# A change to a kernel

A Trainium2 kernel in Tile. Each change is traced through the code before it is run; then its result is given, and at the end why.

## The inputs

From the reference program:

~~~python
D_MODEL = 1024
BATCH = 1
SEQ = 2048
DEPTH = 1
PLE_DIM = 256
D_MIX = D_MODEL
W_GRP = D_MIX // 4
N_HEADS_GRP = 4
HEAD_DIM = W_GRP // N_HEADS_GRP
GMLP_CHUNK = 128
RGLRU_CONV = 4
RGLRU_C = 8.0
HGRN_CHUNK = 64
POOL_WINDOWS = (2, 4, 8, 16)
D_FF = 2816
FFN_CONV = 3
EPS = 1e-6
COLS_A = 2 * W_GRP
COLS_B = 2 * W_GRP
COLS_C = 4 * W_GRP
COLS_D = W_GRP
OFF_B = COLS_A
OFF_C = OFF_B + COLS_B
OFF_D = OFF_C + COLS_C
D_PROJ = OFF_D + COLS_D
kernel_name = "hymba_style_gmlp_rglru_hgrn2_pool_hybrid"
~~~

The reference program's inputs, by name, type and shape:

~~~text
x: float32 [1, 2048, 1024]
p: float32 [1, 1, 2048, 256]
norm1_g: float32 [1, 1024]
w_in: float32 [1, 1024, 2304]
a_ln_g: float32 [1, 256]
a_ln_b: float32 [1, 256]
a_ws: float32 [1, 4, 128, 128]
a_bs: float32 [1, 4, 128]
b_conv_w: float32 [1, 4, 256]
b_conv_b: float32 [1, 256]
b_wa: float32 [1, 4, 64, 64]
b_ba: float32 [1, 256]
b_wx: float32 [1, 4, 64, 64]
b_bx: float32 [1, 256]
b_lam: float32 [1, 256]
c_lb: float32 [1, 256]
c_norm_g: float32 [1, 64]
d_w: float32 [1, 4, 64, 64]
d_scale: float32 [1, 256]
w_out: float32 [1, 1024, 1024]
norm2_g: float32 [1, 1024]
w_up: float32 [1, 1024, 5632]
ffn_conv_w: float32 [1, 3, 5632]
ffn_conv_b: float32 [1, 5632]
w_down: float32 [1, 2816, 1024]
norm3_g: float32 [1, 1024]
w_pe: float32 [1, 256, 1024]
w_pg: float32 [1, 1024, 1024]
final_g: float32 [1024]
~~~

## The kernel

This version passes the check below. Parts that the changes do not touch are left out, as marked.

~~~python
import itertools
from contextlib import ExitStack
from types import SimpleNamespace
import numpy as np
import concourse.bass as bass
import concourse.tile as tile
from concourse import mybir
from concourse.masks import make_identity
from concourse._compat import with_exitstack
F32 = mybir.dt.float32
F32R = mybir.dt.float32r
BF16 = mybir.dt.bfloat16
# ... lines 13 to 16 left out
P = 128
D = 1024
KD = 8
C = 512
NT = 4
FF = 2816
NJ = FF // P
EPS = 1e-6
ZCOL = dict(f0=1280, f1=1408, q0=1024, q1=1152, xb0=512, xb1=640, d0=2048, d1=2176,
            gb0=768, gb1=896, g0=1792, g1=1920, u0=0, u1=128)
ZB = list(ZCOL)
W_Z = {n: i for i, n in enumerate(ZB)}
W_IV = 14
W_OUT = W_IV + 4
W_UP = W_OUT + 8
W_DN = W_UP + 2 * NJ
W_PG = W_DN + NJ
W_PE = W_PG + 8
W_ALL = W_PE + 2
CN = {}
_n = 0
for _name, _w in (("g1", 8), ("g2", 8), ("g3", 8), ("cw", 8), ("cb", 2), ("ba", 2), ("bx", 2), ("lam", 2),
                  ("clb", 2), ("cng", 1), ("ds", 2), ("lg", 2), ("lb", 2), ("fg", 8), ("fw", 132), ("fb", 44)):
# ... lines 40 to 45 stand in the diff
    V, S, G, T = nc.vector, nc.scalar, nc.gpsimd, nc.tensor
    NCH = x.shape[0]
    cst = ctx.enter_context(tc.tile_pool(name="cst", bufs=1))
    wp = ctx.enter_context(tc.tile_pool(name="wp", bufs=2))
    sm = ctx.enter_context(tc.tile_pool(name="sm", bufs=2))
    pm = ctx.enter_context(tc.tile_pool(name="pm", bufs=2, space=PSUM))
# ... lines 52 to 58 stand in the diff
    make_identity(nc, ident)
    mhalf = cst.tile([P, 16], F32, tag="mhalf", name="mhalf")
    G.memset(mhalf, -0.5)
    ones = cst.tile([P, P], F32, tag="ones", name="ones")
    V.memset(ones, 1.0)
    onesr = cst.tile([P, P], F32R, tag="onesr", name="onesr")
    V.tensor_copy(onesr, ones)
    def cc(name, i=0, n=1):
        return col[:, CN[name] + i:CN[name] + i + n]
    ctx.enter_context(tc.manual_schedule(engines={nc.tensor.engine}))
    order = []
    for c in range(NCH):
        order += [W_Z[n] for n in ("f0", "f1", "q0", "q1")] + [W_IV + i for i in range(4)]
        order += [W_Z[n] for n in ("xb0", "xb1", "d0")]
        order += [W_Z[n] for n in (("d1", "gb0") if c else ("gb0", "d1"))]
# ... lines 74 to 97 stand in the diff
    def w_tile(dt=F32R, name="wh"):
        return wp.tile([P, D], dt, tag=name, name=name, bufs=4)
    def w_hl(raw, parts=1, eng=None):
        hi, lo = w_tile(name="wh"), w_tile(name="wl")
        w = D // parts
        for i in range(parts):
            S.activation(hi[:, i * w:(i + 1) * w], raw[:, i * w:(i + 1) * w], AF.Copy)
        for i in range(parts):
            sl = slice(i * w, (i + 1) * w)
            (eng or V).tensor_tensor(lo[:, sl], raw[:, sl], hi[:, sl].bitcast(F32), op=ALU.subtract)
        return hi, lo
    def w_up(g, v):
        H = D // 2
        a11, a12, a21, a22 = g[:, :H], g[:, H:], v[:, :H], v[:, H:]
        x1 = w_hl(g)
        sa = hks[1].tile([P, D], F32, tag="sw", name="sa", bufs=1)
        s2, s1 = sa[:, :H], sa[:, H:]
        V.tensor_tensor(s1, a21, a22, op=ALU.add)
        V.tensor_tensor(s2, s1, a11, op=ALU.subtract)
        x2 = w_hl(sa)
        V.tensor_tensor(s2, a12, s2, op=ALU.subtract)
        V.tensor_tensor(s1, a11, a21, op=ALU.subtract)
        hl = [hks[1].tile([P, H], F32R, tag=t, name=t, bufs=1) for t in ("w5h", "w5l")]
        S.activation(hl[0], a22, AF.Copy)
        V.tensor_tensor(hl[1], a22, hl[0].bitcast(F32), op=ALU.subtract)
        x3 = w_hl(sa)
        def part(x, i):
# ... lines 125 to 135 stand in the diff
        wpos[1] += 1
    def w_load_to(n):
        while wpos[0] < len(order) and wpos[0] < n:
            w_load()
    def w_ahead(eng=None):
        def ready():
# ... lines 142 to 154 stand in the diff
    def w_take(expect):
        wpos[2] += 1
        i, hi, lo = wq.pop(0)
        assert i == expect, (i, expect)
        return hi, lo
    def hkt(name):
        return hks[0].tile([P, C], F32R, tag="hk", name=name)
    def split(src, name, eng=None, mk=None):
        mk = mk or hkt
        hi = mk(name + "h")
        S.activation(hi, src, AF.Copy)
        lo = mk(name + "l")
        (eng or G).tensor_tensor(lo, src, hi.bitcast(F32), op=ALU.subtract)
        return hi, lo
    def block_k(ps, w, hT, k, terms=((1, 0), (0, 1), (0, 0))):
        ks = slice(k * P, (k + 1) * P)
        for i, (a, b) in enumerate(terms):
            T.matmul(ps, w[a][:, ks], hT[k][b], start=(k == 0 and i == 0), stop=(k == KD - 1 and i == 2))
    def block(wi, hT):
        wh, wl = w_next(wi)
        ps = pm.tile([P, C], F32, tag="mm", name="mm")
        for k in range(KD):
# ... lines 177 to 183 stand in the diff
                f, l = first and k == 0, last and k == 1
                sl = slice(i * P, (i + 1) * P)
                if tokens:
                    wsl = slice(k * C, (k + 1) * C)
                    T.matmul(acc[i], al[:, sl], wh[:, wsl], start=f, stop=False)
                    T.matmul(acc[i], ah[:, sl], wl[:, wsl], start=False, stop=False)
                    T.matmul(acc[i], ah[:, sl], wh[:, wsl], start=False, stop=l)
                else:
                    wsl = slice(k * C + i * P, k * C + (i + 1) * P)
                    T.matmul(acc[i][:, ts], wl[:, wsl], ah, start=f, stop=False)
                    T.matmul(acc[i][:, ts], wh[:, wsl], al, start=False, stop=False)
                    T.matmul(acc[i][:, ts], wh[:, wsl], ah, start=False, stop=l)
    def acc4(n=NT):
        return [pa.tile([P, C], F32, tag="acc", name="acc") for _ in range(n)]
    def acc2():
        return [pm.tile([P, C], F32, tag="mm", name="mm") for _ in range(2)]
    banks = itertools.cycle((0, 0, 0, 0, 1, 1, 0, 0, 0, 0, 1, 1))
# ... lines 201 to 206 stand in the diff
    def n_sq(N, xb, pool=False):
        sq = N.tmp() if N.n else N.sum
        if pool:
            G.tensor_tensor(sq, xb, xb, op=ALU.mult)
        else:
            S.activation(sq, xb, AF.Square)
        if N.n:
            V.tensor_tensor(N.sum, N.sum, sq, op=ALU.add)
        N.n += 1
    def n_split(N, eng=None):
        N.hls = split(N.sum, "ns", eng, N.hl)
    def n_ss(N, whole=False, eng=None):
        nt = N.sums[0].shape[1] // P
        ps = px.tile([P, C], F32, tag="mx", name="mx")
        ms = sm.tile([P, nt], F32, tag="ms", name="ms")
        if N.hls:
            for i, t in enumerate(N.hls):
                T.matmul(ps, onesr, t, start=(i == 0), stop=(i == 1))
            dg = N.tmp().rearrange("p (a b) -> p a b", a=nt)
            V.tensor_tensor(dg, ps.rearrange("p (a b) -> p a b", a=nt),
                            ident.unsqueeze(1).broadcast_to([P, nt, P]), op=ALU.mult)
            V.tensor_reduce(ms, dg, axis=mybir.AxisListType.X, op=ALU.add)
            V.tensor_scalar(ms, ms, 1.0 / D, EPS, op0=ALU.mult, op1=ALU.add)
        else:
            for i in range(nt):
                for t in N.sums:
                    T.matmul(ps[:, i:i + 1], t[:, i * P:(i + 1) * P], ones[:, 0:1], start=(t is N.sums[0]),
                             stop=(t is N.sums[-1]))
            V.tensor_scalar(ms, ps[:, :nt], 1.0 / D, EPS, op0=ALU.mult, op1=ALU.add)
        N.r = sm.tile([P, nt], F32, tag=N.rtag, name="rs", bufs=NCH if N.rtag == "rx" else 2)
        G.tensor_tensor(N.r, ms, mhalf[:, :nt], op=ALU.pow)
        if not N.late:
            n_diag(N, whole, eng)
    def n_diag(N, whole=False, eng=None, tag="r"):
        r = N.r
        nt = r.shape[1]
        sh = [P, nt, P]
        def diag(t, e, dt):
            d = N.diag(dt)[:, :nt * P].rearrange("p (a b) -> p a b", a=nt)
            e.tensor_tensor(d, ident.unsqueeze(1).broadcast_to(sh), t.unsqueeze(2).broadcast_to(sh), op=ALU.mult)
            return d.rearrange("p a b -> p (a b)")
        if whole:
            N.d = [(ones, diag(r, V, F32))]
            return
        rh = sm.tile([P, nt], F32R, tag=tag + "h", name="rh")
        V.tensor_copy(rh, r)
        rl = sm.tile([P, nt], F32, tag=tag + "l", name="rl")
        V.tensor_tensor(rl, r, rh.bitcast(F32), op=ALU.subtract)
        N.d = [(onesr, diag(rh.bitcast(F32), V, F32R)), (onesr, diag(rl, eng or G, F32R))]
    def n_rb(N, psum=False):
        n = N.d[0][1].shape[1]
        ps = px.tile([P, C], F32, tag="mx", name="mx")[:, :n]
        for i, (o, d) in enumerate(N.d):
            T.matmul(ps, o, d, start=(i == 0), stop=(i == len(N.d) - 1))
        N.rb = ps
# ... lines 262 to 267 stand in the diff
        return a
    def n_out(N, xb, gname, k, hkt=None, eng=None):
        return split(n_gain(N, xb, gname, k), "hT", eng, hkt)
    def gained(ps, g, name):
        hi = hkt(name + "h")
        S.activation(hi, ps, AF.Identity, scale=g)
        lo = hkt(name + "l")
# ... lines 275 to 284 stand in the diff
            for i in range(4):
                t = xp.tile([P, 2, C], F32, tag="x", name="x")
                nc.sync.dma_start(t, src[c, :, 2 * i:2 * i + 2])
                xs += [t[:, 0], t[:, 1]]
            return xs
        xs0 = []
        for k in range(KD):
            if k % 2 == 0:
                t = xp.tile([P, 2, C], F32, tag="x", name="x")
            xs0.append(t[:, k % 2])
# ... lines 295 to 323 left out
        def mt(tag, name=None, shape=None, bufs=1, dt=F32):
            return m1.tile(shape or [P, 2, C], dt, tag=tag, name=name or tag, bufs=bufs)
        def half(name, shape=None, dt=F32):
            return m1.tile(shape or [P, C], dt, tag="half", name=name, bufs=3)
        def hs(h):
            return slice(h * 64, (h + 1) * 64)
        def n_new1(tag="qk"):
            sr = mt("s4", "nl", [P, 2, 16 + C])
            ta = mt("s2", "na", [P, 2, 16 + C])
            tb = mt(tag, "nb")
# ... lines 334 to 341 left out
        def c_f(st, fb, ps=None):
# ... lines 343 to 351 left out
        def c_q(st, fb, ps=None):
# ... lines 353 to 384 left out
                ps = px.tile([P, 8, 64], F32, tag="mx", name="mx")
# ... lines 386 to 419 left out
            ps = px.tile([P, C], F32, tag="mx", name="mx")
# ... lines 421 to 428 left out
                ps = pa.tile([P, 2, 2, P], F32, tag="acc", name="acc")
# ... lines 430 to 433 left out
        def c_kv(st):
            st.s = []
            for i in range(2):
                pkv = pa.tile([P, 2, 2, P], F32, tag="acc", name="acc")
# ... lines 438 to 441 left out
                for n in range(2):
                    cur = sidx[0]
# ... lines 444 to 450 left out
        def c_o(st):
# ... lines 452 to 454 left out
                pso = pa.tile([P, 2, 2, P], F32, tag="acc", name="acc")
# ... lines 456 to 466 left out
            for i in range(2):
# ... lines 468 to 479 left out
                V.tensor_reduce(ssq[:, i * 8:(i + 1) * 8], osq.rearrange("p n (h v) -> p (n h) v", v=64),
                                axis=mybir.AxisListType.X, op=ALU.add)
# ... lines 482 to 498 left out
                pst = px.tile([P, C], F32, tag="mx", name="mx")
# ... lines 500 to 518 left out
                ps = px.tile([P, 2, P], F32, tag="mx", name="mx")
# ... lines 520 to 526 left out
            ps = px.tile([P, NT, P], F32, tag="mx", name="mx")
# ... lines 528 to 569 left out
        def xor(name):
            return xp.tile([P, C], F32R, tag="xo", name=name, bufs=4)
# ... lines 572 to 600 left out
                ps = px.tile([P, C], F32, tag="mx", name="mx")
# ... lines 602 to 604 left out
                ps = pa.tile([P, C], F32, tag="acc", name="acc")
# ... lines 606 to 635 left out
        def d_in(st, fb):
# ... lines 637 to 650 left out
            lo, up = hs(0), hs(1)
# ... lines 652 to 655 left out
            first = half("first", [P, 2, 16]) if st.c == 0 else None
# ... lines 657 to 668 left out
                ps = pa.tile([P, C], F32, tag="acc", name="acc")
                bdmm(ps, 4 + fb, st.ps[fb])
                st.mix[6 + fb] = gained(ps, cc("ds", fb), "mx")
        with tc.manual_schedule(engines={nc.vector.engine, nc.scalar.engine}):
# ... lines 673 to 686 left out
            psf = [pa.tile([P, C], F32, tag="acc", name="acc") for _ in range(2)]
# ... lines 688 to 696 left out
            def kk(i):
# ... lines 698 to 724 left out
            psq.append(block(W_Z["q1"], u1))
            st = SimpleNamespace(c=0, h1=h1, mix=[None] * 8, gg=[])
# ... lines 727 to 733 left out
            c_q(st, 1, zs[3])
            V.tensor_copy(msk, mf)
            for h in range(4):
                G.affine_select(out=ws[:, h, :], in_=ws[:, h, :], pattern=[[1, P]], compare_op=ALU.is_ge, fill=0.0,
                                base=0, channel_multiplier=-1)
        bds = [c1.tile([P, 6 * P], F32R, tag=t, name=t) for t in ("bdh", "bdl")]
        S.activation(bds[0], bdr, AF.Copy)
# ... lines 741 to 747 stand in the diff
                for fb in range(2):
                    c_f(st, fb)
                n_ss(NX[c - 1])
                for fb in range(2):
                    c_q(st, fb)
            rest = iter([lambda i=i: c_level(st, i) for i in range(7)])
            blocks = [lambda kp=kp: iv(st, kp) for kp in range(4)]
            blocks += [lambda: b_conv(st, 0), lambda: b_conv(st, 1), lambda: d_in(st, 0)]
            for i, blk in enumerate(blocks):
                blk()
                if c or i > 1:
                    next(rest)()
# ... lines 760 to 785 left out
            more = c + 1 < NCH
            if more:
                xs = load1(x, c + 1)
# ... lines 789 to 801 left out
            NX.append(n_new(lambda: sm.tile([P, C], F32, tag="xsum", name="xsum", bufs=1), None, lambda: half("xsq"), None))
            NX[c].rtag, NX[c].late = "rx", True
            for hf in range(2):
                acc = acc4() if hf == 0 else acc2() + acc4(2)
                for i, kp in enumerate((3, 1, 2, 0)):
                    moving(acc, W_OUT + hf * 4 + kp, st.mix[2 * kp:2 * kp + 2], kp == 3, kp == 0)
                    if steps:
                        steps.pop(0)()
                for i in range(4):
                    k = hf * 4 + i
                    xo = xp.tile([P, C], F32, tag="xo", name="xo", bufs=4)
                    nc.sync.dma_start(xo, x[c, :, k])
                    V.tensor_tensor(xo, xo, acc[i], op=ALU.add)
                    nc.sync.dma_start(x1d[c, :, k], xo)
                    n_sq(NX[c], xo)
    with ExitStack() as st:
        c2 = st.enter_context(tc.tile_pool(name="c2", bufs=1, reuse_waits="tile"))
        hks.append(c2)
        st.enter_context(tc.manual_schedule(engines={nc.sync.engine}))
        NP = NCH // 2
# ... lines 822 to 837 stand in the diff
            lo = mk(name + "l", dt=F32R)
            (eng or V).tensor_tensor(lo, src, hi.bitcast(F32), op=ALU.subtract)
            return hi, lo
# ... lines 841 to 891 stand in the diff
        def prod(ps, w, h, first, last):
            for kb in range(4):
                ks = slice(kb * P, (kb + 1) * P)
                for n, (a, b) in enumerate(((1, 0), (0, 1), (0, 0))):
                    T.matmul(ps, w[a][:, ks], h[kb][b], start=(first and kb == 0 and n == 0),
# ... lines 897 to 902 stand in the diff
            for e in range(2):
                rows.append(At("cr", (P, 2 + 2 * C)))
            cg, cv = rows
            lt, rt = slice(2, 2 + C), slice(2 + C, 2 + 2 * C)
            def halo(r, e, after):
                with tc.issue_after(after.ins):
                    S.activation(r[:, :2], hal[:, 2 * j + e], AF.Copy)
            a = pm.tile([P, C], F32, tag="mm", name="mm")
            prod(a, w["A11"], ops["B11"], True, False)
            halo(cg, 0, S.activation(cg[:, lt], a, AF.Copy))
            if pend:
                pend()
            b = acc1()
            prod(b, w["A12"], ops["B21"], True, True)
            V.tensor_tensor(cg[:, lt], cg[:, lt], b, op=ALU.add)
            prod(a, w["S2"], ops["T2"], False, False)
            S.activation(cg[:, rt], a, AF.Copy)
            e = acc1()
            prod(e, w["S1"], ops["T1"], True, False)
            prod(a, w["S3"], ops["T3"], False, True)
            halo(cv, 1, S.activation(cv[:, lt], a, AF.Copy))
            V.tensor_tensor(cv[:, rt], cv[:, lt], e, op=ALU.add)
            c = acc1()
            prod(c, w["A22"], ops["T4"], True, True)
            V.tensor_tensor(cv[:, lt], cv[:, lt], c, op=ALU.add)
            def conv(r, e):
                ch = j + e * NJ
                w0, w1, w2 = (cc("fw", t * 44 + ch) for t in range(3))
                if pr + 1 < NP:
                    G.tensor_copy(hal[:, 2 * j + e], r[:, 2 * C:])
                y = At("y", (P, 2 * C))
                S.activation(y, r[:, 2:], AF.Identity, bias=cc("fb", ch), scale=w2)
                V.scalar_tensor_tensor(y, r[:, 1:1 + 2 * C], w1, y, op0=ALU.mult, op1=ALU.add)
                V.scalar_tensor_tensor(y, r[:, 0:2 * C], w0, y, op0=ALU.mult, op1=ALU.add)
                return y
            yv = conv(cv, 1)
            def finish():
                prod(e, w["S4"], ops["B22"], False, True)
                V.tensor_tensor(cg[:, rt], cg[:, rt], e, op=ALU.add)
# ... lines 942 to 980 stand in the diff
                V.scalar_tensor_tensor(a[:, e], X.xs[2 * kp + e], cc("g3", 2 * kp + e), X.N.rb, op0=ALU.mult, op1=ALU.mult)
            return halves(hl2(a, mk, name="h3"))
        def gate(xv, t, pe, sq):
            V.scalar_tensor_tensor(t, t, 1.0, pe, op0=ALU.add, op1=ALU.mult)
# ... lines 985 to 1079 stand in the diff
            ts = slice(ti * 256, ti * 256 + 256)
            sums = [NF.sum[:, ts]]
            NT_ = SimpleNamespace(sums=sums, hls=None, rbt=NF.rbt, diag=NF.diag, rtag="rs", late=False)
            def sq(xv):
                t = NF.tmp()[:, ts]
                S.activation(t, xv, AF.Square)
                if ti and i == 3:
                    sums.append(t)
                else:
                    V.tensor_tensor(sums[0], sums[0], t, op=ALU.add)
            for i in range(4):
                for k in range(KD):
                    sl = slice(i * P, (i + 1) * P)
                    for j, (a, b) in enumerate(((1, 0), (0, 1), (0, 0))):
                        T.matmul(acc[i][:, ts], wt[k][a][:, sl], h3[k][b][:, ts], start=(k == 0 and j == 0),
                                 stop=(k == KD - 1 and j == 2))
                t = tt("tg")[:, ts]
                S.activation(t, acc[i][:, ts], AF.Tanh, scale=0.5)
                gate(X.xs[4 + i][:, ts], t, pe[i][:, ts], sq)
# ... lines 1099 to 1103 left out
                if ti and i == 2:
                    fin(X, N0, range(2, 4), slice(0, 256))
            if ti == 0:
                N0 = NT_
        N = NT_
        n_ss(N, True)
        n_rb(N, True)
        fin(X, N, range(4), ts)
def layout(x, p, norm1_g, w_in, a_ln_g, a_ln_b, a_ws, a_bs, b_conv_w, b_conv_b, b_wa, b_ba, b_wx, b_bx, b_lam, c_lb,
           c_norm_g, d_w, d_scale, w_out, norm2_g, w_up, ffn_conv_w, ffn_conv_b, w_down, norm3_g, w_pe, w_pg, final_g):
    A = lambda t: np.asarray(t)
    x = A(x)[0]
    SEQ = x.shape[0]
    w_in, w_out, w_up, w_down, w_pe, w_pg = (A(t)[0] for t in (w_in, w_out, w_up, w_down, w_pe, w_pg))
    def blk(w, c0):
        return w.reshape(KD, P, -1)[:, :, c0:c0 + P].transpose(1, 0, 2).reshape(P, D)
    def mov(w, kp, c0):
        return w.reshape(-1, P, w.shape[1])[2 * kp:2 * kp + 2, :, c0:c0 + C].transpose(1, 0, 2).reshape(P, D)
    iv = np.concatenate([w_in[:, 1536:1792], w_in[:, 256:512]], axis=1)
    t = [blk(w_in, ZCOL[n]) for n in ZB]
# ... lines 1124 to 1130 stand in the diff
    def cl(v):
        return A(v).reshape(-1, P).T
    cols = np.concatenate([cl(norm1_g), cl(norm2_g), cl(norm3_g), cl(b_conv_w), cl(b_conv_b), cl(b_ba), cl(b_bx),
                           cl(b_lam), cl(c_lb), cl(np.concatenate([A(c_norm_g)[0]] * 2)), cl(d_scale), cl(a_ln_g),
                           cl(a_ln_b), cl(final_g),
                           cl(ffn_conv_w), cl(ffn_conv_b)], axis=1)
    bd = np.zeros((P, 6, P), x.dtype)
    for i, w in enumerate((b_wa, b_wx, d_w)):
        for h in range(4):
            o = 64 * (h % 2)
            bd[o:o + 64, 2 * i + h // 2, o:o + 64] = A(w)[0, h]
    wsT = A(a_ws)[0].transpose(2, 0, 1)
    bsr = np.repeat(A(a_bs)[0].reshape(2, 2, P), 64, axis=1).transpose(1, 0, 2)
    s = np.arange(P)[:, None]
    masks = np.zeros((P, 7, 64), np.float32)
    for lv in range(7):
        B = 1 << lv
        t0 = np.arange(64)
# ... lines 1149 to 1159 left out
def kernel(**inputs):
# ... lines 1161 to 1165 left out
    for name in _INS:
        a = lay[name]
        arrays[f"in_{name}_dram"] = a
        args.append(nc.dram_tensor(f"in_{name}_dram", a.shape, mybir.dt.from_np(a.dtype), kind="ExternalInput").ap())
    shape = lay["x"].shape
# ... lines 1171 to 1176 left out
~~~

## The check

Each version is built for the chip and then run in the instruction-level simulator with its race detector on. The run must end, and the outputs must be finite and agree with the reference within bounds. A version can fail by a data race, a semaphore race, a deadlock, NaN or inf, wrong values, a read of memory that it has not written, or a refusal by the build. The simulator fills memory that was never written with NaN and refuses most reads of bytes that still belong to an earlier tile. Tile gives a tile its slot at its first write; tiles of one tag take their slots in the order in which the code first writes them, while other ready work may be reordered; a deadlock over slots is found when the kernel is built.

## Change 1, to the kernel above

~~~diff
--- before.py
+++ after.py
@@ -40,6 +40,9 @@
     CN[_name] = _n
     _n += _w
 NCOL = _n
+NK = NJ // 2
+AB11, AB12, AB22, AB21, AT2, AT1 = range(6)
+DOWN = ("P1", "P6", "P7", "P5", "P3", "P4", "P2", "P2")
 @with_exitstack
 def trunk(ctx: ExitStack, tc: tile.TileContext, x, pT, wpk, cols, bd, wsT, bsr, masks, invd, out):
     nc = tc.nc
@@ -52,7 +55,7 @@
     pa = ctx.enter_context(tc.tile_pool(name="pa", bufs=4, space=PSUM))
     px = ctx.enter_context(tc.tile_pool(name="px", bufs=2, space=PSUM))
     x1d = tc.dram_tile([NCH, P, KD, C], F32, name="x1d")
-    actd = tc.dram_tile([NCH // 2, NJ, P, 2, C], F32, name="actd")
+    actd = tc.dram_tile([NK, P, 6, NCH // 2, C], F32, name="actd")
     ppd = tc.dram_tile([NCH, KD, P, C], F32, name="ppd")
     col = cst.tile([P, NCOL], F32, tag="col", name="col")
     ident = cst.tile([P, P], F32, tag="ident", name="ident")
@@ -74,24 +77,51 @@
         order += [W_Z[n] for n in ("gb1", "g0", "g1", "u0", "u1")]
         order += [W_OUT + hf * 4 + kp for hf in range(2) for kp in (3, 1, 2, 0)]
     for pr in range(NCH // 2):
-        order += [W_PE, W_PE + 1] * 2 + [("u", j) for j in range(NJ)]
-        for th in range(2):
-            order += [W_DN + hf * (NJ // 2) + kp for hf in range(2) for kp in range(NJ // 2)]
-        for th in range(2):
-            order += [W_PG + hf * 4 + kp for hf in range(2) for kp in range(4)]
+        order += [W_PE, W_PE + 1] + [("u", j + e * NK) for j in range(NK) for e in range(2)]
+    order += [(p, kk) for p in DOWN for kk in range(NK)]
+    for c in range(NCH):
+        order += [W_PG + hf * 4 + kp for hf in range(2) for kp in range(4)]
     order = order[:-4]
-    wq, wr, hks = [], [], []
+    wq, wr, hks, NX = [], [], [], []
     wpos = [0, 0, 0]
+    def w_new():
+        return wp.tile([P, D], F32, tag="wr", name="wr", bufs=3)
     def w_raw(i, parts=1):
-        raw = wp.tile([P, D], F32, tag="wr", name="wr", bufs=3)
+        raw = w_new()
         w = D // parts
         for n in range(parts):
             nc.sync.dma_start(raw[:, n * w:(n + 1) * w], wpk[i, :, n * w:(n + 1) * w])
         return raw
+    def w_part(*src):
+        raw = w_new()
+        for n, (i, h) in enumerate(src):
+            nc.sync.dma_start(raw[:, n * C:(n + 1) * C], wpk[i, :, h * C:(h + 1) * C])
+        return raw
+    def d_load(p, kk):
+        r0, r1 = W_DN + 2 * kk, W_DN + 2 * kk + 1
+        return dict(P1=lambda: [w_part((r0, 1))], P2=lambda: [w_part((r0, 0))], P4=lambda: [w_part((r1, 1))],
+                    P5=lambda: [w_raw(r1)], P7=lambda: [w_part((r0, 1), (r1, 0))],
+                    P6=lambda: [w_raw(r1), w_part((r0, 1))], P3=lambda: [w_raw(r1), w_raw(r0)])[p]()
+    def d_left(p, t):
+        a, a2 = t[0][:, :C], t[0][:, C:]
+        if p in ("P5", "P6", "P3"):
+            V.tensor_tensor(a, a, a2, op=ALU.add)
+        if p == "P7":
+            V.tensor_tensor(a, a, a2, op=ALU.subtract)
+        if p == "P6":
+            V.tensor_tensor(a, a, t[1][:, :C], op=ALU.subtract)
+        if p == "P3":
+            b = t[1][:, :C]
+            V.tensor_tensor(b, b, t[1][:, C:], op=ALU.add)
+            V.tensor_tensor(a, b, a, op=ALU.subtract)
+        hi, lo = w_tile(name="wh")[:, :C], w_tile(name="wl")[:, :C]
+        S.activation(hi, a, AF.Copy)
+        V.tensor_tensor(lo, a, hi.bitcast(F32), op=ALU.subtract)
+        return hi, lo
     def w_load(parts=1):
         e = order[wpos[0]]
         if isinstance(e, tuple):
-            wr.append([w_raw(W_UP + 2 * e[1] + i) for i in range(2)])
+            wr.append([w_raw(W_UP + 2 * e[1] + i) for i in range(2)] if e[0] == "u" else d_load(*e))
         else:
             wr.append(w_raw(e, parts))
         wpos[0] += 1
@@ -125,11 +155,15 @@
             return tuple(t[:, i * H:(i + 1) * H] for t in x)
         return dict(A11=part(x1, 0), A12=part(x1, 1), S2=part(x2, 0), S1=part(x2, 1), S4=part(x3, 0),
                     S3=part(x3, 1), A22=tuple(hl))
+    def is_up(n):
+        return n < len(order) and isinstance(order[n], tuple) and order[n][0] == "u"
     def w_split(eng=None, parts=1):
         raw = wr.pop(0)
         n = wpos[1]
-        if isinstance(order[n], tuple):
+        if is_up(n):
             wq.append((order[n], w_up(*raw), None))
+        elif isinstance(order[n], tuple):
+            wq.append((order[n],) + d_left(order[n][0], raw))
         else:
             eng = eng or (V if (order[n] >= W_IV or n < 16) and n != 5 else G)
             wq.append((order[n],) + w_hl(raw, parts, eng))
@@ -142,13 +176,13 @@
             n = wpos[1]
             if n == len(order):
                 return False
-            u = isinstance(order[n], tuple)
+            u = is_up(n)
             return n < wpos[2] + (2 if u else 3) and (not u or len(hks) > 1)
         while ready():
             w_load_to(wpos[1] + 1)
             w_split(eng)
         n = wpos[1]
-        w_load_to(n + (1 if n < len(order) and isinstance(order[n], tuple) else 2))
+        w_load_to(n + (1 if is_up(n) else 2))
     def w_next(expect):
         w_ahead()
         return w_take(expect)
@@ -177,7 +211,9 @@
             block_k(ps, (wh, wl), hT, k)
         return ps
     def moving(acc, wi, act, first, last, tokens=False, ts=slice(0, C)):
-        wh, wl = w_next(wi)
+        mul4(acc, w_next(wi), act, first, last, tokens, ts)
+    def mul4(acc, w, act, first, last, tokens=False, ts=slice(0, C)):
+        wh, wl = w
         for i in range(4):
             for k in range(2):
                 ah, al = (a[:, ts] for a in act[k])
@@ -201,6 +237,8 @@
     def acc6():
         return [(pm.tile([P, C], F32, tag="mm", name="mm") if next(banks) else
                  pa.tile([P, C], F32, tag="acc", name="acc")) for _ in range(4)]
+    def acc8():
+        return acc2() + acc4() + [px.tile([P, C], F32, tag="mx", name="mx") for _ in range(2)]
     def n_new(nsum, rb, tmp, diag, hl=None):
         t = nsum()
         return SimpleNamespace(sum=t, sums=[t], hl=hl, hls=None, rbt=rb, tmp=tmp, diag=diag, n=0, rtag="rs", late=False)
@@ -262,6 +300,14 @@
         if not psum:
             N.rb = N.rbt()[:, :n]
             S.activation(N.rb, ps, AF.Copy)
+    def rb_pair(pr, rbp, nd):
+        for i in range(2):
+            N = NX[2 * pr + i]
+            N.diag = nd
+            N.rbt = lambda i=i: rbp[:, i]
+            n_diag(N, False, V, "rx")
+            n_rb(N)
+        return rbp
     def n_gain(N, xb, gname, k):
         a = N.tmp()
         V.scalar_tensor_tensor(a, xb, cc(gname, k), N.rb, op0=ALU.mult, op1=ALU.mult)
@@ -275,10 +321,10 @@
         V.scalar_tensor_tensor(lo, ps, g, hi.bitcast(F32), op0=ALU.mult, op1=ALU.subtract)
         return hi, lo
     with ExitStack() as st:
+        m1 = st.enter_context(tc.tile_pool(name="m1", bufs=1))
         c1 = st.enter_context(tc.tile_pool(name="c1", bufs=1))
+        xp = st.enter_context(tc.tile_pool(name="xp", bufs=4))
         hk = st.enter_context(tc.tile_pool(name="hk", bufs=28))
-        xp = st.enter_context(tc.tile_pool(name="xp", bufs=4))
-        m1 = st.enter_context(tc.tile_pool(name="m1", bufs=1))
         hks.append(hk)
         def load1(src, c):
             xs = []
@@ -741,7 +787,6 @@
         G.tensor_tensor(bds[1], bdr, bds[0].bitcast(F32), op=ALU.subtract)
         carry = SimpleNamespace(hb=halo_b, hprev=hprev, hd=halo_d)
         sidx = [0]
-        NX = []
         for c in range(NCH):
             if c:
                 st = SimpleNamespace(c=c, h1=h1, mix=[None] * 8, gg=[])
@@ -822,16 +867,17 @@
         hal = c2.tile([P, 2 * NJ, 2], F32, tag="hal", name="hal")
         G.memset(hal, 0.0)
         def At(name, shape=(P, 2, C), dt=F32):
-            return c2.tile(list(shape), dt, tag="A", name=name, bufs=5)
+            return c2.tile(list(shape), dt, tag="A", name=name, bufs=6)
         def Ht(name, shape=(P, 2, C), dt=F32):
             return c2.tile(list(shape), dt, tag="hx", name=name, bufs=28)
-        def tt(name, dt=F32, tag="t", bufs=5):
+        def tt(name, dt=F32, tag="t", bufs=4):
             return c2.tile([P, C], dt, tag=tag, name=name, bufs=bufs)
+        def gt(name, dt=F32):
+            return tt(name, dt, "g", 8)
         def nd(dt):
-            return tt("nd", dt, "nd", 2)
+            return gt("nd", dt)
         def n_new2():
-            return n_new(lambda: tt("nsum", F32, "ns", 2), lambda: tt("rb", F32, "rb", 3), lambda: tt("nt"), nd,
-                         lambda name: tt(name, F32R))
+            return n_new(lambda: gt("nsum"), lambda: gt("rb"), lambda: tt("nt"), nd, lambda name: tt(name, F32R))
         def hl2(src, mk, eng=None, name="h"):
             hi = mk(name + "h", dt=F32R)
             S.activation(hi, src, AF.Copy)
@@ -841,51 +887,51 @@
         def halves(hl):
             return [tuple(t[:, i] for t in hl) for i in range(2)]
         def load_p(c):
-            raw = wp.tile([P, 2, C], F32, tag="wr", name="pr", bufs=3)
+            raw = At("pr")
             nc.sync.dma_start(raw, pT[:, :, c * C:(c + 1) * C])
-            return halves(hl2(raw, lambda name, dt: wp.tile([P, 2, C], dt, tag="w" + name[-1], name=name, bufs=4), name="p"))
-        def pe_product(c, pt):
+            hi, lo = [[gt("p", F32R) for _ in range(2)] for _ in range(2)]
+            for k in range(2):
+                S.activation(hi[k], raw[:, k], AF.Copy)
+                V.tensor_tensor(lo[k], raw[:, k], hi[k].bitcast(F32), op=ALU.subtract)
+            return list(zip(hi, lo))
+        def pe_products(pr, pts, stores):
             for hf in range(2):
-                acc = acc6()
-                moving(acc, W_PE + hf, pt, True, True)
-                for i in range(4):
-                    t = tt("pe")
-                    if i % 2:
-                        V.tensor_copy(t, acc[i])
-                    else:
+                w = w_next(W_PE + hf)
+                for e in range(2):
+                    c = 2 * pr + e
+                    acc = acc6()
+                    mul4(acc, w, pts[e], True, True)
+                    for i in range(4):
+                        t = tt("pe")
                         S.activation(t, acc[i], AF.Copy)
-                    nc.sync.dma_start(ppd[c, hf * 4 + i], t)
-        def rb_pair(pr):
-            rbp = c2.tile([P, 2, C], F32, tag="rbp", name="rbp", bufs=1)
-            for i in range(2):
-                N = NX[2 * pr + i]
-                N.diag = nd
-                N.rbt = lambda i=i: rbp[:, i]
-                n_diag(N, False, V, "rx")
-                n_rb(N)
-            return rbp
-        def h2_kb(pr, kb, rbp, ops, mk):
+                        stores.append((ppd[c, hf * 4 + i], t))
+        def flush(stores):
+            while stores:
+                nc.sync.dma_start(*stores.pop(0))
+        def h2_rows(pr, kb):
             rows = []
             for k in (kb, kb + 4):
-                r = mk("hr")
+                r = At("hr")
                 nc.sync.dma_start(r, x1d[2 * pr:2 * pr + 2, :, k].rearrange("c p t -> p c t"))
+                rows.append(r)
+            return rows
+        def h2_kb(rows, kb, rbp, ops):
+            b1, b2 = rows
+            for r, k in zip(rows, (kb, kb + 4)):
                 V.scalar_tensor_tensor(r, r, cc("g2", k), rbp, op0=ALU.mult, op1=ALU.mult)
-                rows.append(r)
-            b1, b2 = rows
             b11 = Ht("b11", dt=F32R)
             S.activation(b11[:, 0], b1[:, 0], AF.Copy)
             V.tensor_tensor(b11[:, 1], b1[:, 0], b11[:, 0].bitcast(F32), op=ALU.subtract)
             ops["B11"].append((b11[:, 0], b11[:, 1]))
             for n, o in zip(("B21", "B22"), halves(hl2(b2, Ht, V, "b2"))):
                 ops[n].append(o)
-            ta = mk("ta")
-            V.tensor_tensor(ta[:, 0], b1[:, 1], b1[:, 0], op=ALU.subtract)
+            V.tensor_tensor(b1[:, 0], b1[:, 1], b1[:, 0], op=ALU.subtract)
             V.tensor_tensor(b1[:, 1], b2[:, 1], b1[:, 1], op=ALU.subtract)
-            V.tensor_tensor(ta[:, 1], b2[:, 1], ta[:, 0], op=ALU.subtract)
-            V.tensor_tensor(b1[:, 0], b2[:, 0], ta[:, 1], op=ALU.subtract)
-            for n, o in zip(("T1", "T2"), halves(hl2(ta, Ht, V, "ta"))):
+            V.tensor_tensor(b2[:, 1], b2[:, 1], b1[:, 0], op=ALU.subtract)
+            V.tensor_tensor(b2[:, 0], b2[:, 0], b2[:, 1], op=ALU.subtract)
+            for n, o in zip(("T4", "T2"), halves(hl2(b2, Ht, V, "tb"))):
                 ops[n].append(o)
-            for n, o in zip(("T4", "T3"), halves(hl2(b1, Ht, G, "tb"))):
+            for n, o in zip(("T1", "T3"), halves(hl2(b1, Ht, V, "ta"))):
                 ops[n].append(o)
         def new_ops():
             return {n: [] for n in ("B11", "B21", "B22", "T1", "T2", "T3", "T4")}
@@ -897,6 +943,7 @@
                              stop=(last and kb == 3 and n == 2), skip_group_check=True)
         def acc1():
             return pa.tile([P, C], F32, tag="acc", name="acc")
+        t1s = {}
         def up(pr, j, ops, pend):
             w = w_next(("u", j))[0]
             rows = []
@@ -942,39 +989,113 @@
                 yg = conv(cg, 0)
                 S.activation(yg, yg, AF.Gelu_apprx_tanh)
                 V.tensor_tensor(yg, yg, yv, op=ALU.mult)
-                nc.sync.dma_start(actd[pr, j], yg.rearrange("p (a b) -> p a b", a=2))
+                kk = j % NK
+                l, r = yg[:, :C], yg[:, C:]
+                t = tt("ts")
+                if j < NK:
+                    V.tensor_tensor(t, r, l, op=ALU.subtract)
+                    t1s[kk] = t
+                    st = ((AB11, l), (AB12, r), (AT1, t))
+                else:
+                    V.tensor_tensor(t, r, t1s.pop(kk), op=ALU.subtract)
+                    st = ((AB21, l), (AB22, r), (AT2, t))
+                for o, v in st:
+                    nc.sync.dma_start(actd[kk, :, o, pr], v)
             return finish
-        def load_x(pr, th):
-            xt = []
+        def load_x(X, i):
+            t = Ht("x2")
+            nc.sync.dma_start(t, x1d[X.c, :, 2 * i:2 * i + 2])
+            X.xt.append(t)
+            X.xs += [t[:, e] for e in range(2)]
+        RIGHT = dict(P1=(AB11,), P2=(AB21,), P3=(AB22,), P4=(AB21, AT2), P5=(AT1,), P6=(AT2,), P7=(AB22, AB12))
+        def d_right(p, kk, q=None):
+            src = [At("ar") for _ in RIGHT[p]]
+            for t, o in zip(src, RIGHT[p]):
+                if q is None:
+                    nc.sync.dma_start(t, actd[kk, :, o])
+                else:
+                    nc.sync.dma_start(t[:, 0], actd[kk, :, o, q])
+            if q is None:
+                if len(src) > 1:
+                    V.tensor_tensor(src[0], src[0], src[1], op=ALU.subtract)
+                return halves(hl2(src[0], Ht, V, "a"))
+            t = Ht("a1", dt=F32R)
+            S.activation(t[:, 0], src[0][:, 0], AF.Copy)
+            V.tensor_tensor(t[:, 1], src[0][:, 0], t[:, 0].bitcast(F32), op=ALU.subtract)
+            return [(t[:, 0], t[:, 1])]
+        def d_prod(p, accs, qs, first, last, sides=()):
+            sides = list(sides)
+            for kk in range(NK):
+                cur = ahead.pop(0)
+                d_ahead()
+                w = w_next((p, kk))
+                for n, q in enumerate(qs):
+                    for i in range(4):
+                        for m, (a, b) in enumerate(((1, 0), (0, 1), (0, 0))):
+                            T.matmul(accs[q][i], w[a][:, i * P:(i + 1) * P], cur[n][b],
+                                     start=(first and kk == 0 and m == 0), stop=(last and kk == NK - 1 and m == 2),
+                                     skip_group_check=True)
+                if sides:
+                    sides.pop(0)()
+        ahead = []
+        rights = [(p, kk) for p in DOWN[:6] for kk in range(NK)] + [("P2", kk, q) for q in range(2) for kk in range(NK)]
+        rights = iter(rights)
+        def d_ahead():
+            while len(ahead) < 3:
+                e = next(rights, None)
+                if e is None:
+                    break
+                ahead.append(d_right(*e))
+        def add(X, k, ps):
+            V.tensor_tensor(X.xs[k], X.xs[k], ps, op=ALU.add)
+        def down(Xs):
+            todo = [(0, 0), (0, 1), (2, 0), (2, 1), (1, 0), (1, 1), (3, 0), (3, 1)]
+            todo += [(c, i) for i in (2, 3) for c in (0, 2, 1, 3)]
+            side = [lambda c=c, i=i: load_x(Xs[c], i) for c, i in todo]
+            d_ahead()
+            def acc():
+                a = acc8()
+                return [a[:4], a[4:]]
+            def to(a, *what):
+                for q in range(2):
+                    for i in range(4):
+                        for e, h in what:
+                            add(Xs[2 * q + e], 4 * h + i, a[q][i])
+            a = acc()
+            both = (0, 1)
+            d_prod("P1", a, both, True, False, side[:11])
+            to(a, (0, 0))
+            d_prod("P6", a, both, False, False, side[11:])
+            to(a, (1, 0))
+            d_prod("P7", a, both, False, True)
+            to(a, (0, 1), (1, 1))
+            a = acc()
+            d_prod("P5", a, both, True, False)
+            to(a, (1, 1))
+            d_prod("P3", a, both, False, True)
+            to(a, (1, 0))
+            def sums(c, ks):
+                for k in ks:
+                    n_sq(Xs[c].N, Xs[c].xs[k])
+            a = acc()
+            side = [lambda c=c, k=k: sums(c, (2 * k, 2 * k + 1)) for c in (1, 3) for k in range(4)]
+            d_prod("P4", a, both, True, True, side + [lambda: [n_split(Xs[c].N, V) for c in (1, 3)]])
+            to(a, (0, 1))
+            a = [acc4(), None]
+            side = [lambda: None, lambda: n_ss(Xs[1].N), lambda: None, lambda: n_rb(Xs[1].N),
+                    lambda: n_ss(Xs[3].N), lambda: None, lambda: n_rb(Xs[3].N), lambda: sums(0, range(4, 6)),
+                    lambda: sums(0, range(6, 8)), lambda: sums(2, range(4, 6)), lambda: sums(2, range(6, 8))]
+            d_prod("P2", a, (0,), True, True, side)
             for i in range(4):
-                t = Ht("x2")
-                nc.sync.dma_start(t, x1d[2 * pr + th, :, 2 * i:2 * i + 2])
-                xt.append(t)
-            return dict(c=2 * pr + th, xt=xt, xs=[t[:, e] for t in xt for e in range(2)])
-        def act_piece(pr, th, kp):
-            raw = At("ar")
-            nc.sync.dma_start(raw, actd[pr, 2 * kp:2 * kp + 2, :, th].rearrange("j p t -> p j t"))
-            return halves(hl2(raw, At, name="a"))
-        def stream(wi, n, piece, sides, acc=None):
-            acc = acc or acc6()
-            nxt = piece(0)
-            for kp in range(n):
-                cur, nxt = nxt, piece(kp + 1) if kp + 1 < n else None
-                moving(acc, wi + kp, cur, kp == 0, kp == n - 1)
-                for f in sides.get(kp, ()):
-                    f()
-            return acc
-        def down(pr, th, sides):
-            X = SimpleNamespace(N=n_new2())
-            sides[0].setdefault(2, []).append(lambda: X.__dict__.update(load_x(pr, th)))
-            for mh in range(2):
-                acc = stream(W_DN + mh * (NJ // 2), NJ // 2, lambda kp: act_piece(pr, th, kp), sides[mh])
-                for i in range(4):
-                    xv = X.xs[mh * 4 + i]
-                    V.tensor_tensor(xv, xv, acc[i], op=ALU.add)
-                    n_sq(X.N, xv)
-            n_split(X.N, V)
-            return X
+                add(Xs[0], i, a[0][i])
+                sums(0, (i,))
+            n_split(Xs[0].N, V)
+            a = [None, acc2() + acc4(2)]
+            d_prod("P2", a, (1,), True, True, [lambda: None] * 4 + [lambda: n_ss(Xs[0].N), lambda: None, lambda: n_rb(Xs[0].N)])
+            for i in range(4):
+                add(Xs[2], i, a[1][i])
+                sums(2, (i,))
+            n_split(Xs[2].N, V)
         def h3_piece(X, kp, mk=At):
             a = At("h3")
             for e in range(2):
@@ -985,95 +1106,86 @@
             V.scalar_tensor_tensor(xv, t, 0.5, xv, op0=ALU.mult, op1=ALU.add)
             sq(xv)
         def load_pe(X, k):
-            t = tt("pl", F32, "pl", 2)
-            nc.sync.dma_start(t, ppd[X.c, k])
+            t = At("pl")
+            for e in range(2):
+                nc.sync.dma_start(t[:, e], ppd[X.c, k + e])
             return t
-        def gates(X, mh, sides, piece=None):
-            def make(kp):
-                if kp < 2 and mh:
-                    return X.h3[kp]
-                p = h3_piece(X, kp, Ht if kp < 2 else At)
-                X.h3.append(p)
-                return p
-            if mh == 0:
-                X.h3 = []
-            acc = stream(W_PG + mh * 4, 4, piece or make, sides)
+        def stream(wi, piece, sides):
+            acc = acc6()
+            nxt = piece(0)
+            for kp in range(4):
+                cur, nxt = nxt, piece(kp + 1) if kp < 3 else None
+                moving(acc, wi + kp, cur, kp == 0, kp == 3)
+                for f in sides.get(kp, ()):
+                    f()
+            return acc
+        def gates(X, mh, sides):
+            def piece(kp):
+                if len(X.h3) <= kp:
+                    X.h3.append(h3_piece(X, kp, Ht))
+                return X.h3[kp]
+            acc = stream(W_PG + mh * 4, piece, sides)
             for i in range(4):
                 k = mh * 4 + i
+                if i % 2 == 0:
+                    pl = load_pe(X, k)
                 t = tt("tg")
                 S.activation(t, acc[i], AF.Tanh, scale=0.5)
-                gate(X.xs[k], t, load_pe(X, k), lambda xv: n_sq(X.NF, xv))
+                gate(X.xs[k], t, pl[:, i % 2], lambda xv: n_sq(X.NF, xv))
         def fin(X, N, ks, ts=slice(0, C)):
             for k in ks:
                 for e in range(2):
                     xv = X.xt[k][:, e, ts]
                     V.scalar_tensor_tensor(xv, xv, cc("fg", 2 * k + e), N.rb, op0=ALU.mult, op1=ALU.mult)
                 nc.sync.dma_start(out[X.c, :, 2 * k:2 * k + 2, ts], X.xt[k][:, :, ts])
-        ops = new_ops()
-        pend = None
+        js = [j + e * NK for j in range(NK) for e in range(2)]
         for pr in range(NP):
-            last = pr + 1 == NP
-            mk = Ht if pr else At
-            if pr == 0:
-                pts = [load_p(i) for i in range(2)]
-                for i in range(2):
-                    pe_product(i, pts[i])
-                    if i == 0:
-                        n_ss(NX[NCH - 1])
-                        rbp = rb_pair(0)
-                for kb in range(4):
-                    h2_kb(pr, kb, rbp, ops, At)
+            ops, stores = new_ops(), []
+            rows = h2_rows(pr, 0)
+            pts = [load_p(2 * pr + i) for i in range(2)]
+            if pr:
+                pend()
             else:
-                for kb in (2, 3):
-                    h2_kb(pr, kb, rbp, ops, At)
-                pts = [load_p(2 * pr + i) for i in range(2)]
-                for i in range(2):
-                    pe_product(2 * pr + i, pts[i])
-                    if i == 0:
-                        n_ss(prev.NF)
-                        n_rb(prev.NF)
-                        fin(prev, prev.NF, range(4))
-            for j in range(NJ):
+                n_ss(NX[NCH - 1])
+            rbp = rb_pair(pr, c2.tile([P, 2, C], F32, tag="rbp", name="rbp", bufs=1), nd)
+            pend = None
+            pe_products(pr, pts, stores)
+            for kb in range(4):
+                nxt = h2_rows(pr, kb + 1) if kb < 3 else None
+                h2_kb(rows, kb, rbp, ops)
+                rows = nxt
+            for j in js:
                 pend = up(pr, j, ops, pend)
-            pend()
-            pend = None
-            nops = new_ops()
-            more = not last
-            box = SimpleNamespace(rbp=None)
-            def rb_next():
-                box.rbp = rb_pair(pr + 1)
-            X0 = down(pr, 0, [{2: [rb_next], 5: [lambda: h2_kb(pr + 1, 0, box.rbp, nops, Ht)]} if more else {}, {}])
-            s = {1: [lambda: n_ss(X0.N)], 3: [lambda: n_rb(X0.N)]}
-            if more:
-                s[6] = [lambda: h2_kb(pr + 1, 1, box.rbp, nops, Ht)]
-            X1 = down(pr, 1, [s, {}])
-            X0.NF = n_new2()
-            gates(X0, 0, {1: [lambda: n_ss(X1.N)], 3: [lambda: n_rb(X1.N)]})
-            gates(X0, 1, {})
-            n_split(X0.NF, V)
-            X1.NF = n_new2()
-            s = {1: [lambda: n_ss(X0.NF)], 2: [lambda: (n_rb(X0.NF), fin(X0, X0.NF, range(4)))]}
-            if not last:
-                gates(X1, 0, s)
-                gates(X1, 1, {})
-                n_split(X1.NF, V)
-                prev, ops, rbp = X1, nops, box.rbp
-        X, NF = X1, X1.NF
-        h3, wt = [], []
-        def h3_stay(kp):
-            h3.extend(h3_piece(X, kp, Ht))
-            return h3[-2:]
+                flush(stores)
+        pend()
+        Xs = [SimpleNamespace(c=c, xt=[], xs=[], h3=[], N=n_new2()) for c in range(NCH)]
+        down(Xs)
+        P0 = None
+        for c in (1, 3, 0):
+            X = Xs[c]
+            X.NF = n_new2()
+            s = {}
+            if P0 is not None:
+                s = {1: [lambda X=P0: n_ss(X.NF)], 2: [lambda X=P0: (n_rb(X.NF), fin(X, X.NF, range(4)))]}
+            gates(X, 0, s)
+            s = {1: [lambda: n_ss(Xs[2].N)], 3: [lambda: n_rb(Xs[2].N)]} if c == 1 else {}
+            gates(X, 1, s)
+            n_split(X.NF, V)
+            P0 = X
+        X = Xs[2]
+        X.NF = NF = n_new2()
+        s = {1: [lambda: n_ss(P0.NF)], 2: [lambda: (n_rb(P0.NF), fin(P0, P0.NF, range(4)))]}
+        wt = []
         def w_stay(i):
             raw = w_raw(W_PG + 4 + i)
             wt.extend(halves(hl2(raw.rearrange("p (a b) -> p a b", a=2), Ht, V, "wt")))
         for i in range(4):
             s.setdefault(i, []).append(lambda i=i: w_stay(i))
-        gates(X, 0, s, h3_stay)
+        gates(X, 0, s)
+        h3 = [h for p in X.h3 for h in p]
         pe = []
         for i in range(2):
-            t = Ht("pe")
-            for e in range(2):
-                nc.sync.dma_start(t[:, e], ppd[X.c, 4 + 2 * i + e])
+            t = load_pe(X, 4 + 2 * i)
             pe += [t[:, 0], t[:, 1]]
         acc = acc2() + acc4(2)
         for ti in range(2):
@@ -1124,7 +1236,10 @@
     t += [mov(iv, kp, 0) for kp in range(4)]
     t += [mov(w_out, kp, hf * C) for hf in range(2) for kp in range(4)]
     t += [blk(w_up, j * P + e * FF) for j in range(NJ) for e in range(2)]
-    t += [mov(w_down, kp, hf * C) for hf in range(2) for kp in range(NJ // 2)]
+    dn = w_down.reshape(NJ, P, 2, C)
+    for kk in range(NK):
+        t += [np.concatenate([dn[kk + NK, :, 0], dn[kk, :, 0]], axis=1),
+              np.concatenate([dn[kk, :, 1], dn[kk + NK, :, 1]], axis=1)]
     t += [mov(w_pg, kp, hf * C) for hf in range(2) for kp in range(4)]
     t += [mov(w_pe, 0, hf * C) for hf in range(2)]
     wpk = np.stack(t)
~~~

### Trace

1. The hunks, in order.
   - Constants `NK = 11`, six activation operand indices, and `DOWN`, a list of eight passes.
   - `actd` becomes `[NK, P, 6, 2, C]`.
   - `order`: per pair it is now W_PE, W_PE+1, then ("u", j) alternating j and j+11; then the down tuples; then W_PG per chunk.
   - `w_part`, `d_load`, `d_left`, `is_up`: tags "wr" (3), "wh" and "wl" (4 each).
   - `moving` is split into `mul4`; `acc8` takes all eight PSUM banks; `rb_pair` moves up and takes `rbp` and `nd`; pools m1, xp and hk change order; `NX` moves out.
   - Second-phase tags: "A" 5 to 6, "t" 5 to 4. A new tag "g" (8 slots) replaces the "nd", "ns" and "rb" tags and also holds the `load_p` tiles.
   - `pe_products` collects its stores in a list that `flush` issues later.
   - `h2_rows`/`h2_kb`, `up`'s stores, `d_right`/`d_prod`/`down`, gates, main loop, layout of `w_down`.

2. Is the new algebra right? Layout puts r0 = [W12, W11] and r1 = [W21, W22].
   - `d_left` gives P1 = W11, P2 = W12, P4 = W22, P5 = W21+W22, P7 = W11−W21, P6 = W21+W22−W11, P3 = W11+W12−W21−W22.
   - The right sides are B11, B21, B21−T2, T1 = B12−B11, B22−B12, T2 = B22−T1 and B22, in the same order as that list.
   - `to`, with direct `add` calls for P2, gives C11 = P1+P2, C12 = P1+P6+P5+P3, C22 = P1+P6+P7+P5, C21 = P1+P6+P7+P4, with P4's sign already turned. This is Winograd's form, so values are sound.

3. Is `h2_kb` in place correct?
   - b1[0] becomes T1 = b12−b11, b1[1] becomes b22−b12 = T3, b2[1] becomes b22−T1 = T2, b2[0] becomes b21−T2 = T4 (up's sign).
   - The names ("T4","T2") on b2 and ("T1","T3") on b1 match. B11, B21 and B22 are split before the overwrites. Per kb there is one b11 tile plus three hi/lo pairs, 7 tiles, so four kb use exactly 28 "hx" slots.

4. Slots of tag "g" in the first trip, pr = 0. Code order is `pts = [load_p(2 * pr + i) for i in range(2)]`, then `n_ss(NX[NCH - 1])`, then `rb_pair(...)`, then `pe_products`.
   - Each `load_p` runs `hi, lo = [[gt("p", F32R) for _ in range(2)] for _ in range(2)]`, 4 tiles, and writes all four at once. Two calls first-write 8 tiles.
   - `gt` is `tt(name, dt, "g", 8)`. Eight slots are therefore full.
   - The TensorE readers of these tiles are `mul4(acc, w, pts[e], True, True)` for hf = 0 and hf = 1. Each slot is free only after a W_PE+1 matmul.

5. What does `rb_pair` need? `N.diag = nd`, and `nd` is `gt("nd", dt)`, again tag "g". `n_diag` with whole False makes two of them, the ninth and tenth tiles. The ninth's first write, `e.tensor_tensor(d, ident...)`, needs a slot that one of the eight "p" tiles must give up.

6. Could the matmuls that free a "p" tile run first? TensorE is under `tc.manual_schedule(engines={nc.tensor.engine})` for the whole kernel, so its order is as written. `n_rb` issues `T.matmul(ps, o, d, ...)` on the diagonals before any `mul4` of `pe_products`. That matmul waits for the diagonal, the diagonal for a "g" slot, the slot for a `mul4` matmul behind it in the same queue. A circle closes.

7. Could the diagonals take their slots before the "p" tiles? Tiles of one tag get first writes in the order the code writes them, and `load_p` stands above `rb_pair`. Could an earlier release help? Within c2, "g" has no user before this. The p tiles have no later reader, and none lacks its hf = 1 reader. Nothing opens the circle.

8. Second place: the deferred stores. `pe_products` first-writes 16 `tt("pe")` tiles on tag "t" (4 slots), while `stores` is flushed only after `up(pr, js[0])`.
   - Without a flush only 4 accumulators can be evacuated. With 6 banks in pa and pm, at most 10 of 16 groups can start, so hf = 1 cannot end.
   - The SP queue is also manual in this phase, so loads traced earlier go first. `w_next(("u", 0))` splits entry ("u", 11) and loads ("u", 1) before the flush.

9. Do those loads depend on hf = 1? "wr" has 3 slots. Before the last raw of ("u", 1), both raws of ("u", 11) and the first of ("u", 1) hold them.
   - To release a raw of ("u", 11), `w_up` must get through `x1 = w_hl(g)` and x2, both on tag "wh".
   - The 4 "wh" slots are then held by W_PE+1 and u0's x1, x2, x3, whose matmuls are at or behind hf = 1.
   - hf = 1 waits for a "t" slot, the slot for a store, the store for the load in front of it. A second circle closes, independent of the first.

10. Remaining places, briefly.
    - `t1s` holds one "t" tile across one finish; four slots suffice.
    - `acc8` takes 2 mm, 4 acc and 2 mx banks, each a whole bank, so open groups do not clear each other's written bits under the Trainium skill's PSUM rules.
    - `d_prod` side functions that use px (`n_ss`, `n_rb`) run during P2, when its accumulators are in pa or pm. No suspicion remains there.
    - In P1 `d_ahead` keeps three pieces, 6 "hx" tiles, beside 16 "x2" tiles and one being made, below 28.

11. Forecast. The "g" cycle is met first, before the first W_PE product, and is fixed by slot count, tag order and TensorE's written order, not by timing. The "t"/store cycle would follow it. Both are slot deadlocks that the build should find, so no output is produced.

Verdict before the run: it deadlocks (chance of passing: 7 in 100).

### Result

The version deadlocked.

~~~text
DeadlockException: Deadlock detected!
Tile rh_9588 (needed by I-9589, InstTensorCopy from kernel.py::290) is waiting for a slot of tag 'rxh' of pool 'sm' (bufs=2); all of that tag's slots are held by rh_6169, rh_6181.
Tile wh_6282 (needed by I-6284, InstActivation from kernel.py::134) is waiting for a slot of tag 'wh' (without tag= or offset=, a tile's tag is its name) of pool 'wp' (bufs=4); all of that tag's slots are held by wh_6036, wh_6068, wh_6265, wh_6272.
Tile nd_6173 (needed by I-6174, InstTensorTensor from kernel.py::284) is waiting for a slot of tag 'g' of pool 'c2' (bufs=8); all of that tag's slots are held by p_6141, p_6142, p_6143, p_6144, p_6151, p_6152, p_6153, p_6154.
Tile w5h_6471 (needed by I-6473, InstActivation from kernel.py::151) is waiting for a slot of tag 'w5h' (without tag= or offset=, a tile's tag is its name) of pool 'c2' (bufs=1); all of that tag's slots are held by w5h_6278.
Tile sa_6462 (needed by I-6463, InstTensorTensor from kernel.py::145) is waiting for a slot of tag 'sw' of pool 'c2' (bufs=1); all of that tag's slots are held by sa_6269.
Tile hr_6412 (needed by I-6413, InstDMACopy from kernel.py::915) is waiting for a slot of tag 'A' of pool 'c2' (bufs=6); all of that tag's slots are held by hr_6135, hr_6137, hr_6362, hr_6364, hr_6387, hr_6389.
If the tiles on a line above must be live at the same time, raise bufs= for their tag or give some of them another tag.
  line 1287, in kernel: with tile.TileContext(nc) as tc:
~~~

## Trying a fix

Steps 4 to 7 found this: nd_6173 waits for tag 'g', whose eight slots p_6141 to p_6154 hold; rh_9588, hr_6412 and the weight tiles queue behind. The diagonals must come before load_p. For step 8's 't' circle, each group's stores are put before the next evacuation.

~~~diff
--- before.py
+++ after.py
@@ -902,4 +902,5 @@
                     acc = acc6()
                     mul4(acc, w, pts[e], True, True)
+                    flush(stores)
                     for i in range(4):
                         t = tt("pe")
@@ -1143,5 +1144,4 @@
             ops, stores = new_ops(), []
             rows = h2_rows(pr, 0)
-            pts = [load_p(2 * pr + i) for i in range(2)]
             if pr:
                 pend()
@@ -1150,4 +1150,5 @@
             rbp = rb_pair(pr, c2.tile([P, 2, C], F32, tag="rbp", name="rbp", bufs=1), nd)
             pend = None
+            pts = [load_p(2 * pr + i) for i in range(2)]
             pe_products(pr, pts, stores)
             for kb in range(4):
~~~

The four diagonals now take 'g' slots while they are free, and their n_rb matmuls free them for the eight p tiles. Each group of four pe tiles finds the previous group's stores already queued before the loads for ("u", 1); only the last four stay deferred, and the first up writes no 't' tile. No space is added. The remaining risk is a slot circle in down or gates, which nothing has run yet. Chance of passing: 77 in 100.

The patched version passed the check.

The pass confirms that the build finds no slot circle in the patched version, `down` and `gates` included, and that its values agree; it was not run on a chip. It cures the fault. The place of `flush(stores)` was not tested alone, so step 8's circle stays unproven. Given up is having the loads and splits of `load_p` traced ahead of `pend()` and `rb_pair`. Another place to watch is the `flush(stores)` after `up`: it still holds the last four stores. The first `up` writes no "t" tile, so nothing in it waits for them; a "t" tile added there would need one of those stores, and the loads ahead of that store would have to be checked.

## Why change 1 failed

The rule that decides the case is that tiles of one tag are first written in code order, as the check's statement says, while TensorE keeps its written order under `manual_schedule`. Where all of a tag's slots are held, their last readers must therefore not all stand behind work that waits for the next tile of that tag.

Before the change the diagonals had tag "nd" with 2 slots of their own, and the tiles of `load_p` lay on "wr", "wh" and "wl". The stores to `ppd` were issued next to each evacuation.

On a chip. The build stops while the instructions are being ordered, so no program exists and nothing reaches a chip.

The trace in hindsight. The forecast was right, and steps 4 to 6 decided it. The recounts hold: 7 "hx" tiles per `kb`, 28 for four; 16 "pe" tiles on 4 "t" slots; 4 evacuated accumulators plus 6 banks make 10. One count in step 10 is off: P1 has only 11 side functions, `side[:11]`, so 11 "x2" tiles are loaded in it and the other five in P6. The 16 are reached there, and with the current piece and three ahead they make 24 "hx" tiles, still below 28.

Steps 8 and 9, the store circle, are not shown by a run: TensorE stalled earlier and no line names tag "t". The patched version does not have it, because 12 of the 16 stores are issued before `w_next(("u", 0))` and the last four "pe" tiles fill the four slots without needing a further store. Its pass agrees with steps 2 and 3 on the algebra, whose lines it keeps.

To carry over. When several tags are merged into one, list the tiles in order of first write and, for each slot, the last reader that frees it; on an engine whose order is fixed, check that, where all the slots are held, these readers do not all stand behind work needing the next tile of that tag. Check likewise that stores held back in a list are issued before any load, in the same fixed queue, that itself waits for the work those stores would free.
